# A change to a kernel

A Trainium2 kernel in raw Bass. Each change is traced through the code before it is run; then its result is given, and at the end why.

## The inputs

From the reference program:

~~~python
D_MODEL = 1024
BATCH = 1
SEQ = 256
DEPTH = 2
N_MIXERS = 2
DIFF_HEAD_DIM = 64
DIFF_HEADS = D_MODEL // (2 * DIFF_HEAD_DIM)
MOBA_HEAD_DIM = 64
MOBA_HEADS = D_MODEL // MOBA_HEAD_DIM
MOBA_BLOCK = 256
MOBA_TOPK = 3
Q_BLOCK = 128
MOBA_Q_CHUNK = 16
D_FF = 2816
N_EXPERTS = 8
TOP_K_EXPERTS = 2
D_EXPERT = 3584
NORM_EPS = 1e-6
SUBLN_EPS = 1e-5
N_DIFF_LAYERS = (DEPTH + 1) // 2
N_MOBA_LAYERS = DEPTH // 2
kernel_name = 'hybrid_diffattn_moba_moe_trunk'
_drawn_inputs = setup_inputs
def setup_inputs(seed: int = 0) -> dict:
    key = jax.random.key(seed)
    ks = jax.random.split(key, 18)
    D = D_MODEL
    nrm = jax.random.normal
    return {
        'x': nrm(ks[0], (BATCH, SEQ, D), jnp.float32),
        'norm_mix': 1.0 + 0.02 * nrm(ks[1], (DEPTH, D), jnp.float32),
        'norm_ffn': 1.0 + 0.02 * nrm(ks[2], (DEPTH, D), jnp.float32),
        'diff_w_qkv': nrm(ks[3], (N_DIFF_LAYERS, D, 3 * D), jnp.float32) * D ** -0.5,
        'diff_w_o': nrm(ks[4], (N_DIFF_LAYERS, D, D), jnp.float32) * D ** -0.5,
        'diff_lambda': 0.1 * nrm(ks[5], (N_DIFF_LAYERS, 4, DIFF_HEAD_DIM), jnp.float32),
        'diff_subln': 1.0 + 0.02 * nrm(ks[6], (N_DIFF_LAYERS, 2 * DIFF_HEAD_DIM), jnp.float32),
        'moba_w_qkv': nrm(ks[7], (N_MOBA_LAYERS, D, 3 * D), jnp.float32) * D ** -0.5,
        'moba_w_o': nrm(ks[8], (N_MOBA_LAYERS, D, D), jnp.float32) * D ** -0.5,
        'ffn_w_gate': nrm(ks[9], (N_DIFF_LAYERS, D, D_FF), jnp.float32) * D ** -0.5,
        'ffn_w_up': nrm(ks[10], (N_DIFF_LAYERS, D, D_FF), jnp.float32) * D ** -0.5,
        'ffn_w_down': nrm(ks[11], (N_DIFF_LAYERS, D_FF, D), jnp.float32) * D_FF ** -0.5,
        'moe_router': nrm(ks[12], (N_MOBA_LAYERS, D, N_EXPERTS), jnp.float32) * D ** -0.5,
        'moe_w_gate': nrm(ks[13], (N_MOBA_LAYERS, N_EXPERTS, D, D_EXPERT), jnp.float32) * D ** -0.5,
        'moe_w_up': nrm(ks[14], (N_MOBA_LAYERS, N_EXPERTS, D, D_EXPERT), jnp.float32) * D ** -0.5,
        'moe_w_down': nrm(ks[15], (N_MOBA_LAYERS, N_EXPERTS, D_EXPERT, D), jnp.float32) * D_EXPERT ** -0.5,
        'final_norm': 1.0 + 0.02 * nrm(ks[16], (D,), jnp.float32),
    }
def setup_inputs(seed=0):
    import zlib
    import numpy as np
    out = dict(_drawn_inputs(seed))
    spreads = {}
    factors = {}
    for name, (base, spread) in spreads.items():
        noise = np.random.default_rng([zlib.crc32(name.encode()), seed]).standard_normal(out[name].shape)
        drawn = base * np.exp(spread * noise) if base else spread * noise
        out[name] = __import__('jax').numpy.asarray(drawn.astype(out[name].dtype))
    for name, factor in factors.items():
        out[name] = (out[name] * factor).astype(out[name].dtype)
    return out
~~~

## The kernel

This version passes the check below. Parts that the changes do not touch are left out, as marked.

~~~python
import math
from contextlib import ExitStack
import numpy as np
import concourse.bass as bass
from concourse import mybir
F32 = mybir.dt.float32
F32R = mybir.dt.float32r
I32 = mybir.dt.int32
U32 = mybir.dt.uint32
ALU = mybir.AluOpType
ACT = mybir.ActivationFunctionType
AX = mybir.AxisListType
P = 128
GROUP = 512
RING = 7
HL = 12
AHEAD = 8
# ... lines 18 to 20 left out
def trunk(nc, x, norm_mix, norm_ffn, diff_w_qkv, diff_w_o, diff_lambda, diff_subln, moba_w_qkv, moba_w_o,
          ffn_w_gate, ffn_w_up, ffn_w_down, moe_router, moe_w_gate, moe_w_up, moe_w_down, final_norm, out):
    _, T, D = x.shape
    TB = T // P
    KD = D // P
    FF = ffn_w_gate.shape[2]
    E, DE = moe_w_gate.shape[1], moe_w_gate.shape[3]
    W = 512
    NF = -(-FF // W)
# ... lines 30 to 44 left out
    QKV = [("qk", 0), ("v", 0), ("qk", 1), ("qk", 2), ("v", 1), ("qk", 3)]
# ... lines 46 to 68 left out
    NS = len(slots)
# ... lines 70 to 72 left out
    NG = first_group[NS]
# ... lines 74 to 99 left out
    MAX_ITEMS = E + 3
# ... lines 101 to 104 left out
    with ExitStack() as ctx:
        def sb(name, shape, dt=F32, stack=ctx):
            return stack.enter_context(nc.sbuf_tensor(name, shape, dt))
        def sem(name):
            return ctx.enter_context(nc.semaphore(name))
        raw = ExitStack()
        ring = [sb(f"ring{r}", [P, SLOT], F32, raw) for r in range(RING)]
        raw.close()
        wlo = [sb(f"wlo{r}", [P, SLOT], F32R) for r in range(RING)]
        whi = sb("whi", [P, HL, GROUP], F32R)
        items = ExitStack()
        slot_rows = sb("slot_rows", [P, D], F32, items)
        y_rows = sb("y_rows", [P, D], F32, items)
        items.close()
        xhi = sb("xhi", [P, KD, T], F32R)
        xlo = sb("xlo", [P, KD, T], F32R)
        resT = sb("resT", [P, KD, T])
        rowbuf = sb("rowbuf", [P, TB, D])
        rt = sb("rt", [P, KD, E])
        expert_no = sb("expert_no", [P, E])
        ident = sb("ident", [P, P])
        ones = sb("ones", [P, P])
        before = sb("before", [P, P])
        slotno = sb("slotno", [P, P])
        gain_rows = sb("gain_rows", [40, P])
        gain_cols = sb("gain_cols", [P, 40])
        small = sb("small", [P, 16])
        ssq = sb("ssq", [P, 2, TB])
        rstd = sb("rstd", [P, 2, TB])
# ... lines 134 to 165 left out
        ihi = sb("ihi", [P, KD, P], F32R)
        ilo = sb("ilo", [P, KD, P], F32R)
        yhi = sb("yhi", [P, D], F32R)
# ... lines 169 to 174 left out
        rt_parts = sb("rt_parts", [P, KD, 2 * E], F32R)
# ... lines 176 to 179 left out
        logitT = sb("logitT", [2 * E, T])
        count = pickT[:, :].rearrange("p (a t) -> p a t", a=2)
        chosen = sb("chosen", [P, 2, TB, E])
        member = sb("member", [P, TB, E], F32R)
        pos = sb("pos", [P, 3, E])
        over = sb("over", [P, 5 + E])
        over2 = sb("over2", [P, 2 + E])
        over4 = sb("over4", [P, 4 + E])
        over_before = sb("over_before", [P, E])
        far = sb("far", [P, TB, E])
        jump = sb("jump", [P, E])
        key_jump = sb("key_jump", [P, 2, TB])
        jump_base = sb("jump_base", [P, E])
        first_place = sb("first_place", [P, E])
        place = sb("place", [P, TB, E])
        taken = sb("taken", [P, 2, TB, E])
        hit = sb("hit", [P, 3, E])
        key = sb("key", [P, 2, TB])
        pairs = sb("pairs", [P, 2, TB, 2])
        row_of = sb("row_of", [P, 2, TB], U32)
# ... lines 200 to 204 left out
        extra_f = sb("extra_f", [P, 4])
        extra = sb("extra", [P, 4], I32)
        psA = ctx.enter_context(nc.psum_tensor("psA", [P, 2, W], F32))
        psB = ctx.enter_context(nc.psum_tensor("psB", [P, 2, W], F32))
        psY = ctx.enter_context(nc.psum_tensor("psY", [P, 4, W], F32))
        x_rows = nc.dram_tensor("x_rows", [T + 1, D], F32, kind="Internal").ap()
        out_rows_of = nc.dram_tensor("out_rows_of", [(MAX_ITEMS + 1) * P, D], F32, kind="Internal").ap()
# ... lines 212 to 221 left out
        group_used = sem("group_used")
# ... lines 223 to 231 left out
        sq_done = sem("sq_done")
        sq_added = sem("sq_added")
        norm_mm = sem("norm_mm")
        norm_eps = sem("norm_eps")
        norm_set = sem("norm_set")
# ... lines 237 to 268 left out
        block_done = sem("block_done")
        block_added = sem("block_added")
        thi_done = sem("thi_done")
        tlo_done = sem("tlo_done")
        rowT_mm = sem("rowT_mm")
        rows_set = sem("rows_set")
        logit_mm = sem("logit_mm")
        logitT_out = sem("logitT_out")
        count_set = sem("count_set")
        rowhi_done = sem("rowhi_done")
        rowlo_done = sem("rowlo_done")
# ... lines 280 to 285 left out
        place_set = sem("place_set")
        pos_set = sem("pos_set")
        table_set = sem("table_set")
        pick_set = sem("pick_set")
        gather_mm = sem("gather_mm")
# ... lines 291 to 297 stand in the diff
        table_in = sem("table_in")
        token_set = sem("token_set")
        slot_rows_in = sem("slot_rows_in")
        gate_set = sem("gate_set")
        y_out = sem("y_out")
        y_stored = sem("y_stored")
# ... lines 304 to 315 left out
        stored = sem("stored")
        block = ctx.enter_context(nc.Block())
        def repeat(ap, dim, n):
            layout = [list(d) for d in ap.ap]
# ... lines 320 to 325 stand in the diff
            return t[:, :, :].rearrange("p b n -> p (b n)")[:, 0:w * TB]
        def hid_parts(c):
            if c % 2 == 0:
                return hhi, hlo
            return [t[:, :, :].rearrange("p (b a) n -> p b (a n)", a=2) for t in (ihi, ilo)]
        def blocks(t, first, n):
            return t[:, first:first + n, :].rearrange("p k t -> p (k t)")
        def T_part(which, first, n):
            return blocks(hid_parts(first // 4)[which], first % 4, n)
        def f(ap):
            return ap.bitcast(F32)
# ... lines 337 to 363 left out
        def out_row(tb):
            return blocks(resT, tb * KD // TB, KD // TB)
        def n_items(eng):
            eng.wait_ge(table_set, 1)
            return eng.value_load(extra[0:1, 0:1], min_val=0, max_val=3) + E
        def slot_landed(i, j):
            last = max(s for s in range(NS) if s % RING == (NS + j) % RING)
# ... lines 371 to 375 left out
        GAIN_ROW = (0, 2 * KD, KD, 3 * KD)
        NORM_OF = {0: 0, 2: 1, 3: 2}
        ADDED = {2: 0, 3: 4}
        PARTS = [(half, tb) for half in range(2) for tb in range(TB)]
        def turned(b, q):
            if b == 0:
                return psY[:, q, :]
            return psA[:, q, :] if q < 2 else psY[:, q - 2, :]
        def raw_block(b, q):
            return psY[:, q, :] if b == 0 else blocks(resT, 2 * q, 2)
        def four(ps):
            return ps[:, :, :].rearrange("p b (a t) -> p (b a) t", t=T)
        def half_of(t, half):
            return t[:, :, half * W:(half + 1) * W]
# ... lines 390 to 395 stand in the diff
                sp.dma_start(rowbuf[:, tb, :], x[0, tb * P:(tb + 1) * P, :]).then_inc(x_in[tb], 16)
            for s, (src, groups) in enumerate(slots):
                if s == 2:
                    sp.dma_start(lam, diff_lambda[0].partition_broadcast(P)).then_inc(lam_in, 16)
                    sp.dma_start(rt[:, :, :], moe_router[0].rearrange("(k p) e -> p k e", p=P)).then_inc(router_in, 16)
                if s >= RING:
                    sp.wait_ge(group_used, first_group[s - RING + 1])
                dst = ring[s % RING][:, 0:groups * GROUP]
                if s in paired:
                    dst = dst.rearrange("p (k a n) -> p k a n", a=2, n=T)
                    first = 0
                    if s == 0:
                        for j in range(3):
                            ks = slice(2 * j, 2 * j + 2)
                            for a in range(2):
                                sp.dma_start(dst[:, ks, a, :], src[:, ks, a, :]).then_inc(head_in[j], 16)
                        first = 6
                    for a in range(2):
                        sp.dma_start(dst[:, first:, a, :], src[:, first:, a, :]).then_inc(slot_full[s % RING], 16)
                else:
                    dst = dst.rearrange("p (k n) -> p k n", n=src.shape[2])
                    sp.dma_start(dst, src).then_inc(slot_full[s % RING], 16)
            used_past = sp.alloc_register("used_past")
            sp.reg_mov(used_past, NG + GS * (1 - RING))
            def load(r, dst, src):
                sp.wait_ge(group_used, used_past)
                sp.dma_start(dst, src).then_inc(slot_full[r], 16)
                sp.reg_add(used_past, used_past, GS)
            def item(i, e):
                for j, (kind, c) in enumerate(item_slots):
                    r = (NS + j) % RING
                    if kind == "down":
                        src = moe_w_down[0][e, c * W:(c + 1) * W, :].rearrange("(g p) n -> p g n", p=P)
                    else:
                        w = moe_w_gate if kind == "gate" else moe_w_up
                        src = w[0][e, :, c * W:(c + 1) * W].rearrange("(k p) n -> p k n", p=P)
                    load(r, ring[r][:, :].rearrange("p (k n) -> p k n", n=src.shape[2]), src)
                    if j == RING:
                        sp.wait_ge(y_out, i + 1)
                        sp.dma_start(out_rows_of[bass.ds(i * P, P), :], y_rows[:, :]).then_inc(y_stored, 16)
            with sp.Fori(0, E) as i:
# ... lines 437 to 442 stand in the diff
            r = NS % RING
            load(r, ring[r][:, :].rearrange("p (k n) -> p k n", n=W), cols(moe_w_gate[0], KD, 0, W))
            for tb in range(TB):
                sp.wait_ge(out_rows, tb + 1)
                sp.dma_start(out[0, tb * P:(tb + 1) * P, :], out_row(tb)).then_inc(stored, 16)
            sp.wait_ge(stored, 16 * TB)
        @block.scalar
        def _(act):
            split = [0]
            def split_to(n):
                n = min(-(-n // lo_piece(n)) * lo_piece(n), NG)
                while split[0] < n:
                    m, size = split[0], hi_piece(split[0])
                    s, g = group_of[m]
                    if s == 0 and g < 6:
                        act.wait_ge(head_in[g // 2], 32)
                    elif s == 0 or g == 0:
                        act.wait_ge(slot_full[s % RING], full_at[s])
                    if m >= HL:
                        act.wait_ge(group_used, m + size - HL)
                    nc.scalar.copy(hi_of(m, size), part_of(ring, s, g, size)).then_inc(hi_done, size)
                    split[0] += size
            def squares(b, q):
# ... lines 466 to 469 left out
                if q >= 2:
                    act.wait_ge(sq_added, 4 * NORM_OF[b] + q - 1)
                nc.scalar.activation(sq_next if q else sq_first, blocks(resT, 2 * q, 2), ACT.Square,
                                     scale=D ** -0.5).then_inc(sq_done, 1)
            def normed_hi(b, q):
# ... lines 475 to 478 left out
                for a in range(2):
                    col = GAIN_ROW[NORM_OF[b]] + 2 * q + a
                    ins = nc.scalar.activation(xhi[:, 2 * q + a, :], raw_block(b, q)[:, a * T:(a + 1) * T], ACT.Copy,
                                               scale=gain_cols[:, col:col + 1])
                ins.then_inc(xhi_done, 1)
            def heads_hi(b, first, last):
                for q in range(first, last):
                    bank = turned(b, q)
                    act.wait_ge(turn_done, TURNS[b] + q + 1)
                    if b == 1:
                        ins = nc.scalar.activation(blocks(xhi, 2 * q, 2), bank, ACT.Copy,
                                                   scale=gain_cols[:, 4 * KD:4 * KD + 1])
# ... lines 491 to 493 left out
            def exps(layer, u):
                n = UNITS * layer + u
                keys = (u % TB + 1) * P
                for i in range(2):
                    act.wait_ge(min_done, 2 * n + i + 1)
                    ins = nc.scalar.activation(probs[:, u % 2, i, 0:keys], psY[:, i, 0:keys], ACT.Exp,
                                               scale=-1.0, bias=score_min[:, layer, u, i:i + 1],
                                               accum_out=prob_sum[:, layer, u, i:i + 1])
                ins.then_inc(exp_done, 1)
            def copy_probT(layer, u):
                n = UNITS * layer + u
                blocks = (u % TB + 1) * (1 if layer == 0 else 2)
# ... lines 506 to 524 left out
            def copy_values(layer, idx):
# ... lines 526 to 529 left out
                for tb in range(TB):
                    ins = nc.scalar.activation(val[:, tb, half * W:(half + 1) * W], ps[:, tb, :], ACT.Copy,
                                               scale=rstd_all[:, T + tb:T + tb + 1])
# ... lines 533 to 543 left out
            for layer in range(2):
# ... lines 545 to 596 left out
                for c in range(NF):
# ... lines 598 to 601 left out
                    last = down_slot[c - 1] if 0 < c < NF - 1 else up_slot[c]
# ... lines 603 to 606 left out
                    nc.scalar.copy(flat(hid_parts(c)[0], w), flat(hidT, w)).then_inc(hhi_done, 1)
# ... lines 608 to 615 left out
            nc.scalar.copy(rt_parts[:, :, 0:E], rt[:, :, :]).then_inc(rt_split, 1)
            nc.scalar.copy(ident_r[:, :], ident[:, :])
            nc.scalar.copy(count[:, 0, :], ones[:, :])
            nc.scalar.copy(count[:, 1, :], before[:, :]).then_inc(count_set, 1)
            def item_split(i, first, last):
                for m in range(first, last, 2):
                    j, g = m // GS, m % GS
                    if g == 0:
                        act.wait_ge(slot_full[(NS + j) % RING], slot_landed(i, j))
# ... lines 625 to 634 stand in the diff
                act.wait_ge(m_hidT, i * NE + (c + 1))
# ... lines 636 to 689 stand in the diff
                done = AHEAD
                for c in range(NE):
                    stop = GS * (item_slot["gate", c] + 1) + AHEAD
                    item_split(i, done, stop)
                    done = stop
                    if c:
                        hidden_hi(i, c - 1)
                    act.wait_ge(group_used, used_at(i, stop - AHEAD))
                    nc.scalar.activation(hid, psA[:, 0, :], ACT.Silu).then_inc(m_silu, 1)
                stop = LAST_TURN + AHEAD
# ... lines 700 to 707 left out
            for half in range(2):
                act.wait_ge(group_used, used_at(n, 4 * half - 4))
                nc.scalar.activation(yhi[:, half * W:(half + 1) * W], psY[:, half, :], ACT.Copy,
                                     scale=gate_of_slot[:, 0:1]).then_inc(yhi_done, 1)
# ... lines 712 to 718 left out
        def _(pool):
            links = [0]
            def link(ins):
                links[0] += 1
                ins.then_inc(chain_pool, 1)
                pool.wait_ge(chain_pool, links[0])
# ... lines 725 to 751 left out
            def root(norm, at):
                pool.wait_ge(norm_eps, norm + 1)
                nc.gpsimd.tensor_tensor(at, at, halfneg[:, 0:TB], ALU.pow).then_inc(norm_set, 1)
# ... lines 755 to 769 left out
            nc.gpsimd.memset(f(yhi[:, :]), 0.0).then_inc(zero_set, 1)
            pool.wait_ge(zero_set, 1)
            pool.dma_start(x_rows[T:T + 1, :], f(yhi[0:1, :])).then_inc(scratch_set, 16)
            pool.dma_start(table_of.rearrange("(p b) c -> p (b c)", p=P),
                           table[:, :, :].rearrange("p b c -> p (b c)")).then_inc(scratch_set, 16)
# ... lines 775 to 777 left out
            nc.gpsimd.tensor_scalar(first_place[:, :], expert_no[:, :], float(P), None, ALU.mult)
            nc.gpsimd.tensor_scalar(jump_base[:, :], expert_no[:, :], -float(P), float(P * (E - 1)), ALU.mult,
                                    ALU.add).then_inc(scales_set, 1)
            root(3, rstd[:, 0, :])
            tt = nc.gpsimd.tensor_tensor
            pool.wait_ge(pos_set, 1)
            link(nc.gpsimd.tensor_scalar(over[:, 5:5 + E], pos[:, 2, :], float(P), None, ALU.is_gt))
# ... lines 785 to 791 stand in the diff
            link(tt(hit[:, :, :], hit[:, :, :], repeat(over[:, 5:5 + E], 1, 3), ALU.mult))
            link(tt(hit[:, :, :], hit[:, :, :], repeat(expert_no[:, :], 1, 3), ALU.mult))
# ... lines 794 to 808 stand in the diff
                                                 pairs[:, a, tb, :], None).then_inc(pairs_out, 16)
            pool.wait_ge(pairs_out, 16 * 4)
            pool.dma_start(table[:, :, :], table_of.rearrange("(b p) c -> p b c", p=P)).then_inc(table_in, 16)
            pool.wait_ge(table_in, 16)
            n = n_items(pool)
            with pool.Fori(0, n) as i:
                pool.wait_ge(y_out, i + 1)
                nc.gpsimd.tensor_copy(gate_of_slot[:, :], table[:, bass.ds(i + 1, 1), 1]).then_inc(gate_set, 1)
                pool.wait_ge(gather_mm, 2 * i + 2)
                nc.gpsimd.tensor_copy(token_of[:, :], table[:, bass.ds(i + 2, 1), 0]).then_inc(token_set, 1)
                pool.wait_ge(table_in, 16)
                pool.wait_ge(token_set, i + 1)
                nc.gpsimd.indirect_dma_start(slot_rows[:, :], None, x_rows[:, :],
                                             bass.IndirectOffsetOnAxis(token_of[:, 0:1], 0)).then_inc(slot_rows_in, 16)
            nc.gpsimd.tensor_copy(last_token[:, 0:1], table[:, bass.ds(n, 1), 0])
            link(nc.gpsimd.tensor_copy(last_token[:, 1:2], table[:, bass.ds(n, 1), 0]))
            pool.wait_ge(y_stored, 16 * (n + 1))
# ... lines 826 to 829 left out
            for a in range(2):
                if a:
                    pool.wait_ge(back_in, 16 * TB)
                for tb in range(TB):
                    nc.gpsimd.indirect_dma_start(rowbuf[:, tb, :], None, out_rows_of[:, :],
                                                 bass.IndirectOffsetOnAxis(row_of[:, a, tb:tb + 1], 0),
                                                 compute_op=ALU.add).then_inc(back_in, 16)
# ... lines 837 to 844 left out
        def _(dve):
            links = [0]
            def link(ins):
                links[0] += 1
                ins.then_inc(chain_dve, 1)
                dve.wait_ge(chain_dve, links[0])
# ... lines 851 to 860 left out
            def normed_lo(b, q):
                dve.wait_ge(xhi_done, 4 * b + q + 1)
                for a in range(2):
                    k, col = 2 * q + a, GAIN_ROW[NORM_OF[b]] + 2 * q + a
# ... lines 865 to 868 left out
            def heads_lo(b, first, last):
                for q in range(first, last):
                    bank = turned(b, q)
# ... lines 872 to 879 left out
            def add_block(bank, q, signal, n=1):
                r = blocks(resT, 2 * q, 2)
                nc.vector.tensor_tensor(r, bank, r, ALU.add).then_inc(signal, n)
            def add_squares(norm, q, part):
                dve.wait_ge(sq_done, 4 * norm + q + 1)
                if q >= 2:
                    dve.wait_ge(sq_added, 4 * norm + q - 1)
                nc.vector.tensor_tensor(sq_first, sq_first, part, ALU.add).then_inc(sq_added, 1)
# ... lines 888 to 892 left out
            def norm_column(norm):
                dve.wait_ge(norm_mm, norm + 1)
                if norm < 3:
                    dst, src = rstd_all[:, T:T + TB], psY[:, 3, T:T + TB]
                else:
                    dst, src = rstd[:, 0, :], psB[:, 0, 0:TB]
# ... lines 899 to 978 left out
            for layer in range(2):
# ... lines 980 to 1060 left out
                for c in range(NF):
# ... lines 1062 to 1076 left out
                    nc.vector.tensor_tensor(here, up_ps, here, ALU.mult).then_inc(hid_done, 1)
                    last = down_slot[c - 1] if 0 < c < NF - 1 else up_slot[c]
# ... lines 1079 to 1091 left out
            def item_halve(i, first, last, step=4):
                for m in range(first, last, step):
                    j, g = m // GS, m % GS
                    dve.wait_ge(hi_done, used_at(i, m + step))
                    nc.vector.tensor_tensor(item_part(wlo, j, g, step), item_part(ring, j, g, step),
                                            f(hi_of(NG + m, step)), ALU.subtract).then_inc(lo_done, step)
            def raw_lo(first, n):
                dve.wait_ge(thi_done, first + n)
                nc.vector.tensor_tensor(T_part(1, first, n), blocks(resT, first, n), f(T_part(0, first, n)),
                                        ALU.subtract).then_inc(tlo_done, n)
            def rows_lo(half):
                dve.wait_ge(rowhi_done, half + 1)
                for tb in range(TB):
                    ins = nc.vector.scalar_tensor_tensor(
                        out=half_rows(xlo, half)[:, tb, :], in0=rowbuf[:, tb, half * W:(half + 1) * W],
                        scalar=rstd[:, 0, tb:tb + 1], in1=f(half_rows(xhi, half)[:, tb, :]), op0=ALU.mult, op1=ALU.subtract)
                ins.then_inc(rowlo_done, 1)
            halve_to(NG)
# ... lines 1110 to 1133 stand in the diff
            dve.wait_ge(logit_half, 1)
            link(nc.vector.tensor_tensor(logit[:, :, :], pair[:, :, 1, :], logit[:, :, :], ALU.add))
            for tb in range(TB):
                ins = nc.vector.max(top[:, tb, :], logit[:, tb, :])
# ... lines 1138 to 1144 left out
            nc.vector.tensor_tensor(member[:, :, :], chosen[:, 0, :, :], chosen[:, 1, :, :], ALU.add).then_inc(member_set, 1)
# ... lines 1146 to 1148 left out
            nc.vector.tensor_tensor(place[:, :, :], psA[:, 0, 0:TB * E].rearrange("p (b e) -> p b e", e=E),
                                    repeat(first_place[:, :], 1, TB), ALU.add).then_inc(place_set, 1)
            dve.wait_ge(place_set, 1)
            link(nc.vector.tensor_tensor(taken[:, :, :, :], chosen[:, :, :, :], repeat(place[:, :, :], 1, 2), ALU.mult))
            link(nc.vector.tensor_reduce(out=key[:, :, :], in_=taken[:, :, :, :], axis=AX.X, op=ALU.add))
            def first_one_hots():
                for tb in range(TB):
                    ins = nc.vector.tensor_scalar(eqA[:, tb, :], slotno[:, :], key[:, 0, tb:tb + 1], None, ALU.is_equal)
                ins.then_inc(pick_set, 1)
            def one_hots():
                dve.wait_ge(pick_set, 1)
                for tb in range(TB):
                    ins = nc.vector.scalar_tensor_tensor(
                        out=pick[:, tb, :], in0=slotno[:, :], scalar=key[:, 1, tb:tb + 1], in1=eqA[:, tb, :],
# ... lines 1163 to 1173 stand in the diff
                nc.vector.tensor_tensor(hlo[:, :, place_of(c)], psB[:, 1, :].rearrange("p (b t) -> p b t", t=P),
                                        f(hhi[:, :, place_of(c)]), ALU.subtract).then_inc(m_hlo, 1)
            first_one_hots()
# ... lines 1177 to 1201 stand in the diff
                done = AHEAD
                for c in range(NE):
                    stop = GS * (item_slot["gate", c] + 1) + AHEAD
                    item_halve(i, done, stop)
                    if c:
                        hidden_lo(i, c - 1)
                    done, stop = stop, GS * (item_slot["up", c] + 1) + AHEAD
# ... lines 1209 to 1211 left out
                    dve.wait_ge(group_used, used_at(i, stop - AHEAD))
                    nc.vector.tensor_tensor(hid, psB[:, 0, :], hid, ALU.mult).then_inc(m_hid, 1)
# ... lines 1214 to 1221 left out
            for half in range(2):
                ws = slice(half * W, (half + 1) * W)
                dve.wait_ge(yhi_done, half + 1)
                nc.vector.scalar_tensor_tensor(out=ylo[:, ws], in0=psY[:, half, :], scalar=gate_of_slot[:, 0:1],
                                               in1=f(yhi[:, ws]), op0=ALU.mult, op1=ALU.subtract).then_inc(ylo_done, 1)
            dve.wait_ge(back_in, 16 * 2 * TB)
            for part, (half, tb) in enumerate(PARTS):
                dve.wait_ge(scatter_mm, part + 1)
                ps, r = psA[:, half, :] if tb else psY[:, 2 + half, :], rowbuf[:, tb, half * W:(half + 1) * W]
                nc.vector.tensor_tensor(r, ps, r, ALU.add).then_inc(add_done, 1)
# ... lines 1232 to 1237 left out
        def _(pe):
            mm = nc.tensor.matmul
# ... lines 1240 to 1290 left out
            def qkv_group(layer, idx, g):
                kind, j = QKV[idx]
                if g == 0 and idx >= 2:
                    last, at = QKV[idx - 2]
# ... lines 1295 to 1362 left out
            def weigh_values(layer, u):
# ... lines 1364 to 1369 left out
                wide = P // heads
                for i in range(heads):
                    for kb in range(tb + 1):
                        c = pair * P + i * wide
# ... lines 1374 to 1382 stand in the diff
            nc.tensor.transpose(psA[:, 0, 0:4 * KD + 1], gain_rows[0:4 * KD + 1, :],
                                ident[0:4 * KD + 1, 0:4 * KD + 1]).then_inc(gains_T, 1)
            pe.wait_ge(consts, 1)
            for tb in range(TB):
                pe.wait_ge(x_in[tb], 16)
                for k in range(KD):
                    ins = nc.tensor.transpose(psY[:, k // 2, k % 2 * T + tb * P:k % 2 * T + (tb + 1) * P],
# ... lines 1390 to 1457 left out
            ins.then_inc(block_done, 1)
            for fb in range(4):
                for n in (end - 5, end - 2, end - 1):
                    ins = last_block(n, fb, n == end - 1)
                if fb == 1:
                    ins.then_inc(block_done, 1)
                if fb == 3:
                    ins.then_inc(group_used, 5)
            def turn_rows(half, tb):
                for k in range(4 * half, 4 * half + 4):
# ... lines 1468 to 1495 stand in the diff
            mm(psA[:, 0, E:2 * E], count[:, 1, :], member[:, 1, :], start=True, stop=False)
# ... lines 1497 to 1509 stand in the diff
                if part:
                    ins.then_inc(gather_mm, 1)
            def turn_slots(i, q):
                pe.wait_ge(slot_rows_in, 16 * i)
                for k in range(4 * q, 4 * q + 4):
                    ins = nc.tensor.transpose(psY[:, 2 + q, (k % 4) * P:(k % 4 + 1) * P], slot_rows[:, k * P:(k + 1) * P],
                                              ident[:, :])
                ins.then_inc(gather_mm, 1)
# ... lines 1518 to 1522 left out
            def item_slot_products(i, j):
# ... lines 1524 to 1530 left out
                for g in range(GS):
# ... lines 1532 to 1540 left out
                    if j == 0:
                        pe.wait_ge(ilo_done, KD * i + (g + 1))
                    if kind == "down":
                        half, k = divmod(g, FBW) if j == IS - 1 else (g % 2, g // 2)
                        ins = three(psY[:, half, :], hhi[:, k, place_of(c)], hlo[:, k, place_of(c)], wh, wl,
                                    c == 0 and k == 0, c == NE - 1 and k == FBW - 1)
                    else:
# ... lines 1548 to 1561 stand in the diff
                    item_slot_products(i, j)
                    if kind == "gate" and c:
                        hidden_turn(i, c - 1)
            pe.wait_ge(ilo_done, KD * n + KD)
# ... lines 1566 to 1587 left out
~~~

## The check

Each version is built for the chip and then run in the instruction-level simulator with its race detector on. The run must end, and the outputs must be finite and agree with the reference within bounds. A version can fail by a data race, a semaphore race, a deadlock, NaN or inf, wrong values, a read of memory that it has not written, or a refusal by the build. The simulator fills memory that was never written with NaN and refuses most reads of bytes that still belong to an earlier tile.

## Change 1, to the kernel above

~~~diff
--- before.py
+++ after.py
@@ -291,7 +291,6 @@
         ihi_done = sem("ihi_done")
         ilo_done = sem("ilo_done")
         zero_set = sem("zero_set")
-        xn_set = sem("xn_set")
         scratch_set = sem("scratch_set")
         pairs_set = sem("pairs_set")
         pairs_out = sem("pairs_out")
@@ -320,6 +319,8 @@
             return bass.AP(ap.tensor, ap.offset, layout[:dim] + [[0, n]] + layout[dim:])
         def half_rows(t, half):
             return t[:, :, :].rearrange("p k t -> p (k t)").rearrange("p (b h n) -> p b h n", b=TB, n=W)[:, :, half, :]
+        def row_parts(t, tb):
+            return t[:, :, :].rearrange("p k t -> p (k t)")[:, tb * D:(tb + 1) * D]
         def place_of(c):
             return slice(c % 2 * P, c % 2 * P + P)
         def flat(t, w):
@@ -390,6 +391,10 @@
         def half_of_bank(half):
             return psY[:, 2 * half:2 * half + 2, :]
         sq_first, sq_next = blocks(hidT, 0, 2), blocks(hidT, 2, 2)
+        raw_sq = (sq_first, sq_next, rowbuf[:, 1, 0:W], rowbuf[:, 1, W:D])
+        SUMMED = 4 * 3 + 2
+        def slot_bank(i, q):
+            return psY[:, q, :] if i is None else psY[:, 2 + q, :]
         @block.sync
         def _(sp):
             for tb in range(TB):
@@ -437,6 +442,7 @@
                 item(i, i)
             n = n_items(sp)
             with sp.If(n > E):
+                sp.wait_ge(table_set, 2)
                 with sp.Fori(E, n) as i:
                     e = sp.value_load(extra[0:1, bass.ds(i - (E - 1), 1)], min_val=0, max_val=E - 1)
                     item(i, e)
@@ -625,10 +631,10 @@
                     act.wait_ge(group_used, used_at(i, m + 2 - HL))
                     nc.scalar.copy(hi_of(NG + m, 2), item_part(ring, j, g, 2)).then_inc(hi_done, 2)
             def gather_hi(i, q):
-                act.wait_ge(gather_mm, 2 * i + (q + 1))
+                act.wait_ge(gather_mm, q + 1 if i is None else 2 * i + (q + 1))
                 for a in range(4):
                     col = GAIN_ROW[3] + 4 * q + a
-                    ins = nc.scalar.activation(ihi[:, 4 * q + a, :], psY[:, 2 + q, a * P:(a + 1) * P], ACT.Copy,
+                    ins = nc.scalar.activation(ihi[:, 4 * q + a, :], slot_bank(i, q)[:, a * P:(a + 1) * P], ACT.Copy,
                                                scale=gain_cols[:, col:col + 1])
                 ins.then_inc(ihi_done, 1)
             def hidden_hi(i, c):
@@ -636,54 +642,55 @@
                 nc.scalar.copy(hhi[:, :, place_of(c)], psB[:, 1, :].rearrange("p (b t) -> p b t", t=P)).then_inc(m_hhi, 1)
             def raw_hi(first, n):
                 nc.scalar.copy(T_part(0, first, n), blocks(resT, first, n)).then_inc(thi_done, n)
-            def raw_square(dst, first):
-                nc.scalar.activation(dst, blocks(resT, first, 2), ACT.Square, scale=D ** -0.5).then_inc(sq_done, 1)
-            split_to(NG)
-            item_split(0, 0, AHEAD // 2)
-            for q in range(2):
-                act.wait_ge(block_added, 2 * q + 2)
-                raw_hi(2 * q, 2)
-            for q in range(2):
-                raw_square(sq_next if q else sq_first, 2 * q)
-            act.wait_ge(zero_set, 1)
-            act.dma_start(out_rows_of[E * P:(MAX_ITEMS + 1) * P, :].rearrange("(b p) n -> p b n", p=P),
-                          repeat(f(yhi[:, :]), 1, MAX_ITEMS + 1 - E)).then_inc(y_stored, 16)
-            act.wait_ge(block_added, 6)
-            raw_hi(4, 2)
-            act.wait_ge(sq_added, 4 * 3 + 1)
-            raw_square(sq_next, 4)
-            for k in range(6, KD):
-                act.wait_ge(block_added, k + 1)
-                raw_hi(k, 1)
-            raw_square(rowbuf[:, 1, W:D], 6)
-            act.wait_ge(logit_mm, 1)
-            nc.scalar.copy(logitT[:, :], psA[0:2 * E, 0, 0:T]).then_inc(logitT_out, 1)
-            for half in range(2):
+            def raw_square(q):
+                nc.scalar.activation(raw_sq[q], blocks(resT, 2 * q, 2), ACT.Square, scale=D ** -0.5).then_inc(sq_done, 1)
+            def rows_out(half):
                 act.wait_ge(rowT_mm, 2 * half + 2)
-                if half == 1:
-                    act.wait_ge(sq_added, 4 * 3 + 3)
                 nc.scalar.copy(half_of(rowbuf, half), half_of_bank(half)).then_inc(rows_set, 1)
-                if half == 0:
-                    item_split(0, AHEAD // 2, AHEAD - 2)
-            act.wait_ge(place_set, 1)
-            nc.scalar.copy(pos[:, :, :], psA[:, 0, 0:3 * E].rearrange("p (b e) -> p b e", e=E)).then_inc(pos_set, 1)
-            act.wait_ge(norm_set, 4)
-            for half in range(2):
+            def rows_hi(half):
                 act.wait_ge(rows_set, half + 1)
                 for tb in range(TB):
                     ins = nc.scalar.activation(half_rows(xhi, half)[:, tb, :], rowbuf[:, tb, half * W:(half + 1) * W],
                                                ACT.Copy, scale=rstd[:, 0, tb:tb + 1])
                 ins.then_inc(rowhi_done, 1)
+            split_to(NG)
+            item_split(0, 0, AHEAD - 2)
+            for q in range(2):
+                act.wait_ge(block_added, 2 * q + 2)
+                raw_hi(2 * q, 2)
+            raw_square(0)
+            act.wait_ge(block_added, 6)
+            raw_hi(4, 2)
+            raw_square(1)
+            raw_square(2)
+            for k in range(6, KD):
+                act.wait_ge(block_added, k + 1)
+                raw_hi(k, 1)
+            raw_square(3)
+            act.wait_ge(logit_mm, 1)
+            nc.scalar.copy(logitT[:, :], psA[0:2 * E, 0, 0:T]).then_inc(logitT_out, 1)
+            act.wait_ge(sq_added, SUMMED)
+            rows_out(0)
+            act.wait_ge(zero_set, 1)
+            act.dma_start(out_rows_of[E * P:(MAX_ITEMS + 1) * P, :].rearrange("(b p) n -> p b n", p=P),
+                          repeat(f(yhi[:, :]), 1, MAX_ITEMS + 1 - E)).then_inc(y_stored, 16)
+            act.wait_ge(norm_set, 4)
+            rows_hi(0)
+            act.wait_ge(place_set, 1)
+            nc.scalar.copy(pos[:, :, :], psA[:, 0, 0:3 * E].rearrange("p (b e) -> p b e", e=E)).then_inc(pos_set, 1)
+            rows_out(1)
+            rows_hi(1)
             act.wait_ge(wdiff, 1)
             nc.scalar.activation(wtmp[:, 0, :], wtmp[:, 1, :], ACT.Exp).then_inc(wexp, 1)
             nc.scalar.activation(small[:, 8:9], ones[:, 0:1], ACT.Silu)
             for q in range(2):
-                gather_hi(0, q)
+                gather_hi(None, q)
             n = n_items(act)
             with act.Fori(0, n) as i:
                 item_split(i, AHEAD - 2, AHEAD)
                 act.wait_ge(gate_set, i + 1)
                 act.wait_ge(y_stored, 16 * (i + 1))
+                act.wait_ge(ilo_done, KD * (i + 1))
                 act.wait_ge(group_used, used_at(i, 0))
                 nc.scalar.activation(y_rows[:, :], psY[:, 0:2, :].rearrange("p b n -> p (b n)"), ACT.Copy,
                                      scale=gate_of_slot[:, 0:1]).then_inc(y_out, 1)
@@ -785,7 +792,11 @@
             link(tt(over2[:, 2:2 + E], over[:, 4:4 + E], over[:, 3:3 + E], ALU.add))
             link(tt(over4[:, 4:4 + E], over2[:, 2:2 + E], over2[:, 0:E], ALU.add))
             link(tt(over_before[:, :], over4[:, 4:4 + E], over4[:, 0:E], ALU.add))
-            tt(extra_f[:, 0:1], over_before[:, E - 1:E], over[:, 4 + E:5 + E], ALU.add)
+            link(tt(extra_f[:, 0:1], over_before[:, E - 1:E], over[:, 4 + E:5 + E], ALU.add))
+            nc.gpsimd.tensor_copy(extra[:, 0:1], extra_f[:, 0:1]).then_inc(table_set, 1)
+            pool.wait_ge(rowhi_done, 2)
+            for tb in range(TB):
+                pool.dma_start(x_rows[tb * P:(tb + 1) * P, :], f(row_parts(xhi, tb))).then_inc(scratch_set, 16)
             for s in range(3):
                 ins = nc.gpsimd.tensor_scalar(hit[:, s, :], over_before[:, :], float(s), None, ALU.is_equal)
             link(ins)
@@ -794,15 +805,25 @@
             for w in (4, 2):
                 link(tt(hit[:, :, 0:w], hit[:, :, 0:w], hit[:, :, w:2 * w], ALU.add))
             link(tt(extra_f[:, 1:4], hit[:, :, 0], hit[:, :, 1], ALU.add))
-            nc.gpsimd.tensor_copy(extra[:, :], extra_f[:, :]).then_inc(table_set, 1)
-            pool.wait_ge(rows_set, 2)
+            nc.gpsimd.tensor_copy(extra[:, 1:4], extra_f[:, 1:4]).then_inc(table_set, 1)
+            link(nc.gpsimd.tensor_scalar(jump[:, :], over_before[:, :], float(P), None, ALU.mult))
+            link(tt(jump[:, :], jump[:, :], jump_base[:, :], ALU.add))
+            link(nc.gpsimd.tensor_scalar(far[:, :, :], pos[:, 0:TB, :], float(P), None, ALU.is_ge))
+            link(tt(far[:, :, :], far[:, :, :], repeat(jump[:, :], 1, TB), ALU.mult))
+            pool.wait_ge(pick_set, 2)
+            link(tt(taken[:, :, :, :], chosen[:, :, :, :], repeat(far[:, :, :], 1, 2), ALU.mult))
+            for w in (4, 2, 1):
+                link(tt(taken[:, :, :, 0:w], taken[:, :, :, 0:w], taken[:, :, :, w:2 * w], ALU.add))
+            link(tt(key_jump[:, :, :], key[:, :, :], taken[:, :, :, 0], ALU.add))
+            link(nc.gpsimd.tensor_scalar(key_jump[:, :, :], key_jump[:, :, :], float(P), None, ALU.add))
+            nc.gpsimd.tensor_copy(row_of[:, :, :], key_jump[:, :, :]).then_inc(pairs_set, 1)
+            pool.wait_ge(rowlo_done, 2)
+            pool.wait_ge(scratch_set, 16 * 4)
             for tb in range(TB):
-                tt(out_row(tb), rowbuf[:, tb, :], repeat(rstd[:, 0, tb], 1, D), ALU.mult).then_inc(xn_set, 1)
-            for tb in range(TB):
-                pool.wait_ge(xn_set, tb + 1)
-                pool.dma_start(x_rows[tb * P:(tb + 1) * P, :], out_row(tb)).then_inc(scratch_set, 16)
+                pool.dma_start(x_rows[tb * P:(tb + 1) * P, :], f(row_parts(xlo, tb)),
+                               accum_op=ALU.add).then_inc(scratch_set, 16)
             pool.wait_ge(pairs_set, 2)
-            pool.wait_ge(scratch_set, 16 * 4)
+            pool.wait_ge(scratch_set, 16 * 6)
             for a in range(2):
                 for tb in range(TB):
                     nc.gpsimd.indirect_dma_start(table_of[:, :], bass.IndirectOffsetOnAxis(row_of[:, a, tb:tb + 1], 0),
@@ -1110,24 +1131,26 @@
             dve.wait_ge(rt_split, 1)
             nc.vector.tensor_tensor(rt_parts[:, :, E:2 * E], rt[:, :, :], f(rt_parts[:, :, 0:E]),
                                     ALU.subtract).then_inc(rt_split, 1)
-            item_halve(0, 0, AHEAD // 2)
+            item_halve(0, 0, AHEAD // 2, 2)
             dve.wait_ge(block_done, 1)
             for q in range(2):
                 add_block(psA[:, q, :], q, block_added, 2)
+            dve.wait_ge(block_done, 2)
+            add_block(psB[:, 0, :], 2, block_added, 2)
             for q in range(2):
                 raw_lo(2 * q, 2)
-            add_squares(3, 1, sq_next)
-            dve.wait_ge(block_done, 2)
-            add_block(psB[:, 0, :], 2, block_added, 2)
-            raw_lo(4, 2)
             dve.wait_ge(group_used, NG)
             for a in range(2):
                 r = resT[:, 6 + a, :]
                 nc.vector.tensor_tensor(r, psB[:, 1, a * T:(a + 1) * T], r, ALU.add).then_inc(block_added, 1)
+            raw_lo(4, 2)
             for a in range(2):
                 raw_lo(6 + a, 1)
-            add_squares(3, 2, sq_next)
-            add_squares(3, 3, rowbuf[:, 1, W:D])
+            for q in range(2):
+                dve.wait_ge(sq_done, 4 * 3 + 2 * q + 2)
+                if q:
+                    dve.wait_ge(sq_added, SUMMED - 1)
+                nc.vector.tensor_tensor(raw_sq[q], raw_sq[2 * q], raw_sq[2 * q + 1], ALU.add).then_inc(sq_added, 1)
             dve.wait_ge(logit_mm, 2)
             pair = psA[:, 1, 0:2 * TB * E].rearrange("p (b h e) -> p b h e", h=2, e=E)
             nc.vector.tensor_copy(logit[:, :, :], pair[:, :, 0, :]).then_inc(logit_half, 1)
@@ -1163,11 +1186,11 @@
                         op0=ALU.is_equal, op1=ALU.add)
                 ins.then_inc(pick_set, 1)
             def gather_lo(i, q):
-                dve.wait_ge(ihi_done, 2 * i + (q + 1))
+                dve.wait_ge(ihi_done, q + 1 if i is None else 2 * i + (q + 1))
                 for a in range(4):
                     k, col = 4 * q + a, GAIN_ROW[3] + 4 * q + a
                     nc.vector.scalar_tensor_tensor(
-                        out=ilo[:, k, :], in0=psY[:, 2 + q, a * P:(a + 1) * P], scalar=gain_cols[:, col:col + 1],
+                        out=ilo[:, k, :], in0=slot_bank(i, q)[:, a * P:(a + 1) * P], scalar=gain_cols[:, col:col + 1],
                         in1=f(ihi[:, k, :]), op0=ALU.mult, op1=ALU.subtract).then_inc(ilo_done, 1)
             def hidden_lo(i, c):
                 dve.wait_ge(m_hhi, i * NE + (c + 1))
@@ -1177,25 +1200,16 @@
             one_hots()
             rows_lo(0)
             nc.vector.tensor_tensor(wtmp[:, 0, :], top[:, :, 1], top[:, :, 0], ALU.subtract).then_inc(wtmp_set, 1)
+            item_halve(0, AHEAD // 2, AHEAD - 2, 2)
             dve.wait_ge(wtmp_set, 1)
             nc.vector.tensor_tensor(wtmp[:, 1, :], wtmp[:, 0, :], rstd[:, 0, :], ALU.mult).then_inc(wdiff, 1)
             rows_lo(1)
-            item_halve(0, AHEAD // 2, AHEAD - 2, 2)
-            dve.wait_ge(table_set, 1)
-            link(nc.vector.scalar_tensor_tensor(out=jump[:, :], in0=over_before[:, :], scalar=float(P),
-                                                in1=jump_base[:, :], op0=ALU.mult, op1=ALU.add))
-            link(nc.vector.scalar_tensor_tensor(out=far[:, :, :], in0=pos[:, 0:TB, :], scalar=float(P),
-                                                in1=repeat(jump[:, :], 1, TB), op0=ALU.is_ge, op1=ALU.mult))
-            link(nc.vector.tensor_tensor(taken[:, :, :, :], chosen[:, :, :, :], repeat(far[:, :, :], 1, 2), ALU.mult))
-            link(nc.vector.tensor_reduce(out=key_jump[:, :, :], in_=taken[:, :, :, :], axis=AX.X, op=ALU.add))
-            nc.vector.scalar_tensor_tensor(out=row_of[:, :, :], in0=key[:, :, :], scalar=float(P), in1=key_jump[:, :, :],
-                                           op0=ALU.add, op1=ALU.add).then_inc(pairs_set, 1)
+            gather_lo(None, 0)
             dve.wait_ge(wexp, 1)
             link(nc.vector.tensor_scalar(wtmp[:, 1, :], wtmp[:, 0, :], 1.0, None, ALU.add))
             link(nc.vector.reciprocal(pairs[:, 0, :, 1], wtmp[:, 1, :]))
             nc.vector.tensor_tensor(pairs[:, 1, :, 1], pairs[:, 0, :, 1], wtmp[:, 0, :], ALU.mult).then_inc(pairs_set, 1)
-            for q in range(2):
-                gather_lo(0, q)
+            gather_lo(None, 1)
             n = n_items(dve)
             with dve.Fori(0, n) as i:
                 item_halve(i, AHEAD - 2, AHEAD, 2)
@@ -1374,9 +1388,9 @@
                         ins = mm(psY[:, 3, i * wide:(i + 1) * wide], probsT[:, u % 2, i * (tb + 1) + kb, :],
                                  val[:, kb, c:c + wide], start=kb == 0, stop=kb == tb)
                 ins.then_inc(pv_done, 1)
-            def keep_clock(n):
+            def keep_clock(n, bank=None):
                 for _ in range(n):
-                    nc.tensor.transpose(psB[:, 1, 0:P], ident[:, :], ident[:, :])
+                    nc.tensor.transpose((psB[:, 1, :] if bank is None else bank)[:, 0:P], ident[:, :], ident[:, :])
             pe.wait_ge(ident_set, 1)
             keep_clock(16)
             pe.wait_ge(gains_in, 16 * 3)
@@ -1468,28 +1482,31 @@
                     ins = nc.tensor.transpose(psY[:, 2 * half + tb, k % 4 * P:(k % 4 + 1) * P],
                                               resT[:, k, tb * P:(tb + 1) * P], ident[:, :])
                 ins.then_inc(rowT_mm, 1)
+            def logits(first, last):
+                for k in range(first, last):
+                    pe.wait_ge(tlo_done, k + 1)
+                    for which in (0, 1):
+                        ins = mm(psA[0:2 * E, 0, 0:T], rt_parts[:, k, :], T_part(which, k, 1),
+                                 start=k == 0 and which == 0, stop=k == KD - 1 and which == 1)
+                return ins
             pe.wait_ge(rt_split, 2)
-            for k in range(KD):
-                pe.wait_ge(tlo_done, k + 1)
-                for which in (0, 1):
-                    ins = mm(psA[0:2 * E, 0, 0:T], rt_parts[:, k, :], T_part(which, k, 1), start=k == 0 and which == 0,
-                             stop=k == KD - 1 and which == 1)
-            ins.then_inc(logit_mm, 1)
-            turn_rows(0, 0)
+            logits(0, 4)
+            keep_clock(4, psA[:, 1, :])
+            logits(4, KD).then_inc(logit_mm, 1)
+            for tb in range(TB):
+                turn_rows(0, tb)
             pe.wait_ge(logitT_out, 1)
             for tb in range(TB):
                 ins = nc.tensor.transpose(psA[:, 1, 2 * tb * E:2 * (tb + 1) * E], logitT[:, tb * P:(tb + 1) * P],
                                           ident[0:2 * E, 0:2 * E])
             ins.then_inc(logit_mm, 1)
-            turn_rows(0, 1)
-            pe.wait_ge(sq_added, 4 * 3 + 3)
-            for tb in range(TB):
-                for a in range(2):
-                    ins = mm(psB[:, 0, tb:tb + 1], sq_first[:, a * T + tb * P:a * T + (tb + 1) * P], ones[:, 0:1],
-                             start=a == 0, stop=a == 1)
+            pe.wait_ge(sq_added, SUMMED)
+            for q in range(2):
+                for tb in range(TB):
+                    for a in range(2):
+                        ins = mm(psB[:, 0, tb:tb + 1], raw_sq[q][:, a * T + tb * P:a * T + (tb + 1) * P], ones[:, 0:1],
+                                 start=q == 0 and tb == 0 and a == 0, stop=q == 1 and a == 1, skip_group_check=True)
             ins.then_inc(norm_mm, 1)
-            for tb in range(TB):
-                turn_rows(1, tb)
             pe.wait_ge(count_set, 1)
             pe.wait_ge(member_set, 1)
             mm(psA[:, 0, 0:E], count[:, 1, :], member[:, 0, :], start=True, stop=True)
@@ -1497,13 +1514,15 @@
             mm(psA[:, 0, E:2 * E], count[:, 0, :], member[:, 0, :], start=False, stop=True)
             mm(psA[:, 0, 2 * E:3 * E], count[:, 0, :], member[:, 0, :], start=True, stop=False)
             mm(psA[:, 0, 2 * E:3 * E], count[:, 0, :], member[:, 1, :], start=False, stop=True).then_inc(pos_mm, 1)
+            for tb in range(TB):
+                turn_rows(1, tb)
             rows_hi = xhi[:, :, :].rearrange("p k t -> p (k t)")
             rows_lo = xlo[:, :, :].rearrange("p k t -> p (k t)")
             def gather_part(q, part):
                 rows_ = (rows_hi, rows_lo)[part]
                 for tb in range(TB):
                     for k in range(4 * q, 4 * q + 4):
-                        ins = mm(psY[:, 2 + q, (k % 4) * P:(k % 4 + 1) * P],
+                        ins = mm(psY[:, q, (k % 4) * P:(k % 4 + 1) * P],
                                  rows_[:, tb * D + k * P:tb * D + (k + 1) * P], pick[:, tb, :],
                                  start=part == 0 and tb == 0 and k % 4 == 0, stop=part == 1 and tb == TB - 1,
                                  skip_group_check=True)
@@ -1548,14 +1567,15 @@
                         ps = (psA if kind == "gate" else psB)[:, 0, :]
                         ins = three(ps, ihi[:, g, :], ilo[:, g, :], wh, wl, g == 0, g == KD - 1)
                     ins.then_inc(group_used, 1)
-            keep_clock(10)
+            keep_clock(9)
             pe.wait_ge(pick_set, 2)
             for q in range(2):
                 pe.wait_ge(rowhi_done, q + 1)
                 gather_part(q, 0)
-            for q in range(2):
+                keep_clock(4)
                 pe.wait_ge(rowlo_done, q + 1)
                 gather_part(q, 1)
+            keep_clock(8)
             n = n_items(pe)
             with pe.Fori(0, n) as i:
                 for j, (kind, c) in enumerate(item_slots):
~~~

### Trace

1. The hunks in order.
- `xn_set` removed.
- New views `row_parts`, `raw_sq` and `slot_bank`; `SUMMED` = 14.
- SP waits `table_set` 2 before reading the expert numbers.
- ACT: `gather_hi` takes None and reads `psY[:, q]`; `raw_square`, `rows_out` and `rows_hi` are reordered; the item loop gains an `ilo_done` wait.
- Pool: early `extra[:, 0:1]` and `table_set`; `x_rows` is now filled from `xhi` and accumulated from `xlo`; `jump`, `far`, `taken`, `key_jump` and `row_of` move here from DVE.
- DVE: smaller halving steps, squares summed in two adds, routing removed, gathers interleaved.
- PE: `keep_clock` takes a bank, logits split, norm sums over two buffers, `turn_rows` moved, gather output into psY banks 0 and 1.

2. Do the square counters agree? The old code names 12 as the base of `sq_added` for norm 3. `sq_done` rises to 13, 14, 15 and 16. DVE q=0 waits 14 and computes sq0+sq1 into `raw_sq[0]`, giving 13. q=1 waits `sq_done` 16 and `sq_added` 13, then computes sq2+sq3 into `raw_sq[1]`, giving 14. The overwrite of `raw_sq[1]` thus follows its read. `rows_out(0)` overwrites `rowbuf[:, 1, 0:W]`, which is `raw_sq[2]`, only after `SUMMED`. Closed.

3. Does the norm accumulation lose a partial? `start` is true only for q=0, tb=0, a=0. The Trainium skill's PSUM page says that this clears the bits of the whole bank, and a matmul without the flag overwrites where the bit is clear. Column 1 is therefore overwritten first and then accumulated; column 0 keeps its bits. All four squares enter once. The old reader of psB bank 0, `add_block(psB[:, 0, :], 2, ...)`, precedes the `tlo_done` counts that PE has passed.

4. Do ACT and DVE stall before the final residual adds? ACT `item_split(0, 0, 6)` with m=4 needs `group_used` NG+4+2-12 = NG-6. The final increment of 5 leaves NG-5 before it, so the wait is met. `item_halve(0, 0, 4, 2)` needs `hi_done` values that ACT produces before `raw_hi`. `block_added` goes 2, 4, 6, 7, 8, matching ACT's waits 2, 4, 6, 7, 8. No cycle appears.

5. Can `keep_clock(4, psA[:, 1, :])` collide with DVE? `logits(0, 4)` has waited `tlo_done` 4. Both `raw_lo` calls come after the psA adds, and their completion through `thi_done` requires `block_added` 4. The bank is free. The bits of bank 0, where the logits accumulate, are untouched.

6. Is the new gather bank safe? PE writes `psY[:, 0]` after `rowhi_done` 1, which ACT gives after `rows_out(0)` has read both banks 0 and 1. `psY[:, 2:4]` is read by `rows_out(1)` and not written by this gather. ACT then reads bank q after `gather_mm` q+1, and DVE after `ihi_done` q+1. For item 0 the ACT read of `psY[:, 0:2]` waits `ilo_done` 8, after DVE's last read. PE writes `down` results only after j=0, whose g=7 waits `ilo_done` 8. Closed for PSUM.

7. Pool counts. `scratch_set` has 32 from the zero row and the table, 64 after the two `xhi` DMAs, and 96 after the two accumulates. The waits 16*4 and 16*6 match. Each accumulate follows the plain write of its rows. `row_of` equals key + P + jump as before. `pick_set` 2 follows DVE's use of `taken` and its write of `key`. `pairs_set` gets one from Pool and one from DVE, and 2 is waited. `extra[:, 0:1]` is ready at `table_set` 1, and the rest at 2, which SP awaits. These hold.

8. Who else owns the bytes of `xhi`, now a DMA source? The allocations read `slot_rows = sb("slot_rows", [P, D], F32, items)`, `y_rows = sb("y_rows", [P, D], F32, items)`, `items.close()`, `xhi = sb("xhi", [P, KD, T], F32R)`. The first two take 4096 bytes per partition each and are released; `xhi` takes 8*256*4 = 8192 bytes from the same place. So `slot_rows` is flat elements 0..1023 and `y_rows` is 1024..2047, exactly `row_parts(xhi, 1)`. The old DMA read `out_row(tb)` in `resT`, so it did not meet this alias.

9. Is the `y_rows` write of ACT's first trip ordered after the DMA of `row_parts(xhi, 1)`? Pool waits `rowhi_done` 2, then issues both DMAs; they are finished only at `scratch_set` 64, which only Pool waits. ACT writes `y_rows` after these waits, with i=0:
- `n_items(act)`: `table_set` 1, incremented before Pool issues the DMAs.
- `gate_set` 1: the loop increments it only after `y_out` 1, which is this very ACT write. The first increment must therefore stand in left-out setup lines; the printed Pool code from `root(3, ...)` to the loop has none.
- `y_stored` 16: ACT's own DMA of zeros from `yhi`, which waits only `zero_set`.
- `ilo_done` 8: from DVE, through `ihi_done`, `gather_mm`, `rowhi_done`, `rowlo_done` and `pick_set`. None comes from Pool after the DMA.
- `group_used` NG: the PE count.
- The item split waits concern `slot_full` and `group_used`.

None carries the DMA's completion. Could PE wait on it indirectly? `slot_rows_in` at 16 or more is met in `turn_slots`, which belongs to the item loop and comes after `ilo_done` 8 for item 0; it is not a predecessor of this ACT write.

10. Do Pool's later waits help? `pool.wait_ge(scratch_set, 16 * 4)` and `16 * 6` protect Pool's own accumulates, table and indirect load into `slot_rows`. So the first half, `slot_rows`, is safe. The second half has ACT as its writer. The DMA skill page says that data has landed only when the full completion increment arrives, so issue gives no guarantee about the source having been read. ACT can replace rows 128..255 of the high part while the DMA reads them. The `xlo` source has no such printed alias.

11. Weighing. Banks, counts and the deadlock candidates close. The `ilo_done` wait protects `psY` and the PE and DVE reads of `xhi`, but not the DMA read. The unordered pair exists on every build: DMA read of `row_parts(xhi, 1)` against ACT's first `y_rows` write. Values may well come out right if the DMA is early, but the detector should report the pair first. The residual doubt is where the left-out first `gate_set` increment stands. The forecast is a data race in SBUF.

Verdict before the run: it fails with a data race (chance of passing: 15 in 100).

### Result

The version failed with a data race.

~~~text
RaceCondition: Single-core race (core 0)
WRITE(y_rows) without proper synchronization with prior op READ(xhi) that updates scratch_set to 64, but this WRITE only waited on scratch_set >= 0. The prior op is SDMA packets on SWDGE queue 0 (qPoolDynamic) engines 0,1,2,3,4,5,6,7,8,9,10,11,12,13,14,15 (#3 on engine 0).
Prior Instruction I-1830 :  PL DMACopy out=[dt.float32@x_rows_set+131072:[[1024, 128], [1, 1024]]] in=[dt.float32@xhi_set+1024:[[2048, 128], [1, 1024]]] queue=qPoolDynamic mode=Copy oob_is_err=True cce_op=AluOpType.bypass single_packet=False ant_dge_precooked=False  update:S[scratch_set]+=16
Current Instruction I-1270 : ACT Activation wait:S[group_used]>=R[Activation_tmp_1267] out=[dt.float32@y_rows_set:[[1024, 128], [1, 1024]]] in=[dt.float32@psY_set:[[2048, 128], [1, 1024]], 0, dt.float32@gate_of_slot_set:[[1, 128], [1, 1]], 0] func=ActivationFunctionType.Copy  update:S[y_out]++1
~~~

## Trying a fix

Step 9 found this fault: xhi_set+1024 is row_parts(xhi, 1), whose 4096 bytes per partition are y_rows. The message's scratch_set count of 64 belongs to that Pool DMA, and I-1270 is ACT's first y_rows write, which waits for no scratch_set count.

~~~diff
--- before.py
+++ after.py
@@ -687,4 +687,5 @@
                 gather_hi(None, q)
             n = n_items(act)
+            act.wait_ge(scratch_set, 16 * 4)
             with act.Fori(0, n) as i:
                 item_split(i, AHEAD - 2, AHEAD)
~~~

ACT now waits for 64, the sum of the zero row, the table and both xhi DMAs, before any trip writes y_rows. The two later increments to 96 are issued after Pool has itself waited for 64, so they cannot race with the wait. Pool needs only rowhi_done 2 and earlier results, so no cycle appears. The doubt left is a hidden second fault in the moved routing, the accumulates or a left-out alias of xlo. Chance of passing: 85 in 100.

The patched version passed the check.

The pass confirms that ACT's missing wait was the fault, and shows no second one in the simulator; the patched version was not run on a chip. The patch cures the fault: 64 is reached only when both `xhi` DMAs are complete. It gives up the overlap of those DMAs with ACT's first `item_split(i, AHEAD - 2, AHEAD)`. The same wait directly before the `y_rows` write would keep that overlap; that form was not run.

## Why change 1 failed

The deciding rule is the one from the Trainium skill's DMA page that step 10 cites: only the full completion increment shows that a transfer has finished.

Before the change, the token rows were stored from `resT`, and the reads of `xhi` by PE and DVE were ordered through `gather_mm` and `rowlo_done`.

A chip could store bytes of ACT's first `y_rows` write as the high parts of token rows 128 to 255; not run.

The trace in hindsight. The forecast was right. Step 8 found the shared bytes and step 9 tested ACT's waits; both hold. Step 9 placed the first `gate_set` increment in left-out setup lines. The message settles that doubt: whatever that increment follows, it did not order the write after the DMA's completion. The patched version supports steps 2 to 7, since those places are unchanged in it, as far as the simulator goes. The trace named no second fault, and the run showed none.

To carry over. When a change gives a buffer a new asynchronous DMA reader, list every tensor allocated over the same bytes and check that each later writer, on the issuing engine too, is ordered, directly or through a chain, after that DMA's completion, for example by a wait for its full completion count. One exception is a writer that is itself a DMA: within one ring, that is one queue of one DMA engine, a later packet's write already comes after an earlier packet's read.
